# A change to a kernel

A Trainium2 kernel in Tile. Each change is traced through the code before it is run; then its result is given, and at the end why.

## The inputs

From the reference program:

~~~python
D_MODEL = 1024
BATCH = 1
SEQ = 256
DEPTH = 1
DEC_BATCH = 1
DEC_SEQ = 1024
PAST_LEN = 128
SSD_WIDTH = D_MODEL
SSD_HEADDIM = 64
SSD_HEADS = SSD_WIDTH // SSD_HEADDIM
SSD_GROUPS = 2
SSD_HPG = SSD_HEADS // SSD_GROUPS
SSD_STATE = 128
SSD_CHUNK = 128
CONV_K = 5
CONV_CH = SSD_WIDTH + 2 * SSD_GROUPS * SSD_STATE
GLA_HEADS = 4
GLA_KEY = D_MODEL // 2
GLA_VAL = D_MODEL
GLA_DK = GLA_KEY // GLA_HEADS
GLA_DV = GLA_VAL // GLA_HEADS
GLA_LOWRANK = 16
GLA_GATE_NORM = 16.0
GLA_CHUNK = 64
MIX_WIDTH = SSD_WIDTH + GLA_VAL
IN_SIZES = (SSD_WIDTH, SSD_WIDTH, SSD_GROUPS * SSD_STATE, SSD_GROUPS * SSD_STATE, SSD_HEADS, SSD_HEADS,
            GLA_KEY, GLA_KEY, GLA_VAL, GLA_VAL, GLA_LOWRANK)
IN_PROJ = sum(IN_SIZES)
MEM_TOKENS = 256
MEM_HEADS = 4
MEM_HD = D_MODEL // MEM_HEADS
D_FF = 4 * D_MODEL
ALPHA = (2 * DEPTH) ** 0.25
BETA = (8 * DEPTH) ** -0.25
LN_EPS = 1e-5
RMS_EPS = 1e-5
kernel_name = "hybrid_ssd_gla_memory_encoder"
_first_inputs = setup_inputs
~~~

The reference program's inputs, by name, type and shape:

~~~text
x_prompt: float32 [1, 256, 1024]
x_sample: float32 [1, 1024, 1024]
mem_prompt: float32 [1, 256, 1024]
mem_sample: float32 [1, 256, 1024]
w_in: float32 [1, 1024, 5680]
conv_w: float32 [1, 5, 1536]
conv_b: float32 [1, 1536]
a_log_f: float32 [1, 16]
a_log_b: float32 [1, 16]
dt_bias_f: float32 [1, 16]
dt_bias_b: float32 [1, 16]
d_skip: float32 [1, 16]
ssd_norm_g: float32 [1, 1024]
w_gk_f: float32 [1, 16, 512]
b_gk_f: float32 [1, 512]
w_gk_b: float32 [1, 16, 512]
b_gk_b: float32 [1, 512]
gla_norm_g: float32 [1, 256]
w_out: float32 [1, 2048, 1024]
ln1_g: float32 [1, 1024]
ln1_b: float32 [1, 1024]
w_mq: float32 [1, 1024, 1024]
w_mk: float32 [1, 1024, 1024]
w_mv: float32 [1, 1024, 1024]
w_mo: float32 [1, 1024, 1024]
ln2_g: float32 [1, 1024]
ln2_b: float32 [1, 1024]
w_ff1: float32 [1, 1024, 4096]
w_ff2: float32 [1, 4096, 1024]
ln3_g: float32 [1, 1024]
ln3_b: float32 [1, 1024]
~~~

## The kernel

This version passes the check below. Parts that the changes do not touch are left out, as marked.

~~~python
from contextlib import ExitStack
import concourse.bass as bass
import concourse.tile as tile
from concourse import mybir
from concourse._compat import with_exitstack
from concourse.masks import make_identity
F32 = mybir.dt.float32
F32R = mybir.dt.float32r
BF16 = mybir.dt.bfloat16
U8 = mybir.dt.uint8
AF = mybir.ActivationFunctionType
ALU = mybir.AluOpType
PSUM = bass.MemoryType.PSUM
DRAM = bass.MemoryType.DRAM
P = 128
NT = 10
TOK = NT * P
SEQS = ((0, 2), (2, 10))
FIRST = {0, 2}
LAST = {1, 9}
D = 1024
KD = D // P
ALPHA = 2.0 ** 0.25
EPS = 1e-5
WIDTHS = ((0, 256), (256, 512), (768, 512))
NIO = 8
ATANH = [1.0 / (2 * i + 1) for i in range(1, 9)]
@with_exitstack
def encoder_layer(ctx: ExitStack, tc: tile.TileContext, A, out, hook=None):
    nc = tc.nc
    PE, DVE, ACT, POOL, SP = nc.tensor, nc.vector, nc.scalar, nc.gpsimd, nc.sync
    dram = ctx.enter_context(tc.tile_pool(name="dram", bufs=1, space=DRAM))
    cst = ctx.enter_context(tc.tile_pool(name="cst", bufs=1))
    ring = ctx.enter_context(tc.tile_pool(name="ring", bufs=1))
    psum = ctx.enter_context(tc.tile_pool(name="psum", bufs=8, space=PSUM))
    ctx.enter_context(tc.manual_schedule(engines={mybir.EngineType.PE}))
    S = {}
    def scratch(name, shape):
        S[name] = dram.tile(shape, F32, name=name)
        return S[name]
# ... lines 41 to 59 left out
    d_x2 = scratch("d_x2", [NT, P, D])
    d_h = scratch("d_h", [16, P, 7, 640])
    ident = cst.tile([P, P], F32, name="ident")
    make_identity(nc, ident)
    nhalf = cst.tile([P, 1], F32, name="nhalf")
    DVE.memset(nhalf, -0.5)
    def pst(name="ps"):
        return psum.tile([P, 512], F32, tag="ps", name=name)
    def f32(ap):
        return ap.bitcast(F32)
    def pool_of(e, name, bufs=1, side=None):
        return e.enter_context(tc.tile_pool(name=name, bufs=bufs, reuse_waits="tile", side=side))
    gmix = cst.tile([P, 16], F32, name="gmix")
    def load_raw(src):
        raw = ring.tile([P, D], F32, tag="raw", name="raw", bufs=2)
        SP.dma_start(raw, src)
        return raw
    spare = []
    early_raw = []
    def wsplit(src, gain, in_spare, eng=DVE):
        raw = early_raw.pop(0) if early_raw else load_raw(src)
        w = (spare[0] if in_spare else ring).tile([P, 2, D], F32R, tag="w", name="w", bufs=spare[1] if in_spare else 6)
        if gain is None:
            ACT.activation(w[:, 0], raw, AF.Copy)
            eng.tensor_tensor(w[:, 1], raw, f32(w[:, 0]), op=ALU.subtract)
        else:
            ACT.activation(w[:, 0], raw, AF.Copy, scale=gain)
            DVE.scalar_tensor_tensor(out=w[:, 1], in0=raw, scalar=gain, in1=f32(w[:, 0]),
                                     op0=ALU.mult, op1=ALU.subtract)
        return w
# ... lines 90 to 100 left out
    def ahead(n):
        while len(ready) < min(used[0] + n, len(specs)):
            sp = specs[len(ready)]
            if sp[2] and not spare:
                return
            ready.append(wsplit(*sp))
    def weights(n, more=2):
        ahead(n + more)
        used[0] += n
        return ready[used[0] - n:used[0]]
    def ch_major(w, xh, xl, spans):
        return ch_majors([w], xh, xl, spans)[0]
    def ch_majors(ws, xh, xl, spans):
        pss = [[pst() for _ in spans] for _ in ws]
        for k in range(KD):
            for w, ps in zip(ws, pss):
                wv = w.rearrange("p s (k c) -> p s k c", k=KD)
                for i, (s, xx) in enumerate(((0, xh), (0, xl), (1, xh))):
                    for t, (o, n) in zip(ps, spans):
                        PE.matmul(t[:, :n], wv[:, s, k, :], xx[k][:, o:o + n],
                                  start=(k == 0 and i == 0), stop=(k == KD - 1 and i == 2))
        return pss
    def tok_major(ws, xh, xl, t):
        return tok_majors(ws, xh, xl, [t])[0]
    def tok_majors(ws, xh, xl, ts):
        pss = [pst() for _ in ts]
        for k in range(KD):
            wv = ws[k // 2].rearrange("p s (k c) -> p s k c", k=2)
            for t, ps in zip(ts, pss):
                sl = slice(t * P, (t + 1) * P)
                for i, (xx, s) in enumerate(((xh, 0), (xh, 1), (xl, 0))):
                    PE.matmul(ps, xx[k][:, sl], wv[:, s, k % 2, :],
                              start=(k == 0 and i == 0), stop=(k == KD - 1 and i == 2))
        return pss
    def transpose_split(src, th, tl, t):
        for h in range(2):
            ps = pst()
            for j in range(4):
                k = 4 * h + j
                PE.transpose(ps[:, j * P:(j + 1) * P], src[:, k * P:(k + 1) * P], ident)
            hv = th[:, 4 * h:4 * h + 4, t * P:(t + 1) * P]
            lv = tl[:, 4 * h:4 * h + 4, t * P:(t + 1) * P]
            pv = ps.rearrange("p (k c) -> p k c", k=4)
            ACT.activation(hv, pv, AF.Copy)
            DVE.tensor_tensor(lv, pv, f32(hv), op=ALU.subtract)
    def layer_norm(pool, r, gb, o):
        st = pool.tile([P, 2, 6], F32, tag="lnst", name="lnst")
        for h in range(2):
            DVE.bn_stats(st[:, h, :], r[:, h * 512:(h + 1) * 512])
        mv = pool.tile([P, 2], F32, tag="lnmv", name="lnmv")
        DVE.bn_aggr(mv, st)
        rs = pool.tile([P, 1], F32, tag="lnrs", name="lnrs")
        POOL.tensor_scalar_add(rs, mv[:, 1:2], EPS)
        POOL.tensor_tensor(rs, rs, nhalf, op=ALU.pow)
        DVE.scalar_tensor_tensor(out=r, in0=r, scalar=mv[:, 0:1], in1=gb[:, 0], op0=ALU.subtract, op1=ALU.mult)
        DVE.scalar_tensor_tensor(out=o, in0=r, scalar=rs, in1=gb[:, 1], op0=ALU.mult, op1=ALU.add)
    def rms_scale(pool, ss, n, width, eps):
        POOL.tensor_scalar(ss, ss, 1.0 / width, eps, op0=ALU.mult, op1=ALU.add)
        POOL.tensor_tensor(ss, ss, nhalf.to_broadcast([P, n]), op=ALU.pow)
    def parted(pool, src, tag, bufs, eng=None):
        t = pool.tile([P, 2, src.shape[-1]], F32R, tag=tag, name=tag, bufs=bufs)
        ACT.activation(t[:, 0], src, AF.Copy)
        (eng or DVE).tensor_tensor(t[:, 1], src, f32(t[:, 0]), op=ALU.subtract)
        return t
    def mm3(ps, a, b, start=True, stop=True):
        for i, (p, q) in enumerate(((0, 0), (0, 1), (1, 0))):
            PE.matmul(ps, a[:, p], b[:, q], start=start and i == 0, stop=stop and i == 2)
    esc = ExitStack()
    sc = pool_of(esc, "sc", side="right")
    tokT = {n: sc.tile([P, NT, 2, 16], F32, name=n) for n in ("dtT", "acsT", "wdT", "eaT", "aclT")}
    dec = sc.tile([P, 2, 16, NT], F32, name="dec")
    gmid = sc.tile([P, 2, 4, NT], F32, name="gmid")
    gend = sc.tile([P, 2, 4, NT], F32, name="gend")
    grat = sc.tile([P, 2, 4, NT], F32, name="grat")
    dskip = sc.tile([P, 16], F32, name="dskip")
    e1 = ExitStack()
    p1 = pool_of(e1, "p1")
    xh = p1.tile([P, KD, TOK], F32R, name="xh")
    xl = p1.tile([P, KD, TOK], F32R, name="xl")
# ... lines 180 to 183 left out
    def t5(name, dt=F32):
        return w5.tile([P, 1284], dt, tag="t5", name=name, bufs=11)
    reset = w5.tile([P, TOK + 1], BF16, name="reset")
    DVE.memset(reset, 1.0)
    DVE.memset(reset[:, 0:TOK + 1:P], 0.0)
    small = w5.tile([P, 2 + 12 * 6], F32, name="small")
# ... lines 190 to 192 left out
    wgk = w5.tile([96, 2, 4, P], F32R, name="wgk")
    lrT = w5.tile([96, TOK], F32R, name="lrT")
# ... lines 195 to 198 left out
        raw = t5("xraw")
# ... lines 200 to 211 left out
    ps, first = ch_majors(weights(2), xhk, xlk, WIDTHS)
# ... lines 213 to 225 left out
    H = slice(64, 128)
    for d in range(2):
        SP.dma_start(d_u[d], u[64 + 32 * d:80 + 32 * d, :TOK])
    Q = TOK // 4
# ... lines 230 to 239 left out
        DVE.tensor_scalar(r, e, 2.0, None, op0=ALU.add)
        DVE.reciprocal(r, r)
        DVE.tensor_tensor(s, e, r, op=ALU.mult)
        DVE.tensor_tensor(r, s, s, op=ALU.mult)
# ... lines 244 to 246 left out
        DVE.scalar_tensor_tensor(out=p, in0=p, scalar=1.0, in1=s, op0=ALU.add, op1=ALU.mult)
        DVE.tensor_scalar(uq, uq, 0.0, None, op0=ALU.max)
        DVE.scalar_tensor_tensor(out=p, in0=p, scalar=2.0, in1=uq, op0=ALU.mult, op1=ALU.add)
# ... lines 250 to 252 left out
    def dt_path():
        e_, r_, s_ = (t5(n) for n in ("dte", "dtr", "dts"))
        e, r, p = (t[H, :TOK] for t in (e_, r_, p_))
        nega = w5.tile([P, 1], F32, name="nega")
        ACT.activation(nega, alog, AF.Exp)
        DVE.tensor_scalar(nega, nega, -1.0, None, op0=ALU.mult)
        DVE.tensor_scalar(e, p, nega[H], None, op0=ALU.mult)
# ... lines 260 to 266 left out
        for d, (lo, at) in enumerate(((64, P - 1), (96, 0))):
# ... lines 268 to 272 left out
        DVE.tensor_tensor(r, r, p, op=ALU.mult)
# ... lines 274 to 324 left out
    def defer(n, f):
        later.append([n, f])
    def run_later():
        todo = []
        for e in later[:]:
            e[0] -= 1
            if e[0] == 0:
                later.remove(e)
                todo.append(e[1])
        for f in todo:
            f()
# ... lines 336 to 348 left out
    def ratios():
        for d in range(2):
            for s0, s1 in SEQS:
                if d == 0:
                    a, b = slice(s0 + 1, s1), slice(s0, s1 - 1)
                else:
                    a, b = slice(s0, s1 - 1), slice(s0 + 1, s1)
                o = grat[:, d, :, b]
                POOL.tensor_tensor(o, gend[:, d, :, b], gmid[:, d, :, b], op=ALU.subtract)
                POOL.tensor_tensor(o, o, gmid[:, d, :, a], op=ALU.add)
                ACT.activation(o, o, AF.Exp, scale=1.0 / 16.0)
    defer(3, ratios)
    NV = 4
    ws = weights(4)
    for t in range(NV):
        ps = tok_major(ws, xhk, xlk, t)
# ... lines 365 to 369 left out
    ub = [w5.tile([P, 1288], F32, name=f"ub{i}") for i in range(2)]
    for t in ub:
        POOL.memset(t, 0.0)
    OFF = {0: 2, 256: 262, 768: 774}
    def conv(b, t):
        acc = t5("cacc")
# ... lines 376 to 381 left out
        for o, (lo, n) in ((0, (0, 256)), (256, (260, 1024))):
            DVE.scalar_tensor_tensor(out=acc[:, o:o + n], in0=s[:, lo:lo + n], scalar=1.0, in1=acc[:, lo:lo + n],
                                     op0=ALU.add, op1=ALU.mult)
        sv = acc[:, :TOK].rearrange("p (c l) -> p c l", c=NT)
        if b >= 8:
            SP.dma_start(d_bc[:, :, b - 8, :].rearrange("c p l -> p c l"), sv)
        if b < 10:
            defer(3 if b < 2 else 2, lambda: conv_transposed(b, sv))
    def conv_transposed(b, sv):
        xt = t5("cxt")
        for c0, cn in ((0, 4), (4, 4), (8, 2)):
            ps = pst()
            for i in range(cn):
                PE.transpose(ps[:, i * P:(i + 1) * P], sv[:, c0 + i, :], ident)
            ACT.activation(xt[:, c0 * P:(c0 + cn) * P], ps[:, :cn * P], AF.Copy)
        dst = d_x[:, :, b * P:(b + 1) * P] if b < 8 else d_bt[:, :, b - 8, :]
        ACT.dma_start(dst.rearrange("c p l -> p c l"), xt[:, :TOK].rearrange("p (c l) -> p c l", c=NT))
    for b in range(12):
        ps = ch_major(weights(1)[0], xhk, xlk, WIDTHS)
# ... lines 401 to 407 left out
    ws = weights(4)
# ... lines 409 to 414 left out
    dfac = io.tile([P, NT, 16], F32, name="dfac")
    def load_io(src, name):
        t = io.tile([P, D], F32, tag="io", name=name, bufs=NIO)
        if src is not None:
            SP.dma_start(t, src)
        return t
    def ssd_load(c):
        b = {"x": load_io(d_x[c], "x")}
        b["cc"] = io.tile([P, 2, P], F32, tag="cc", name="cc", bufs=2)
        SP.dma_start(b["cc"], d_bc[c, :, 2:4])
        if c not in LAST:
            b["hb"] = load_io(d_hb[c], "hb")
            b["bt"] = io.tile([P, 2, P], F32, tag="bt", name="bt", bufs=2)
            SP.dma_start(b["bt"], d_bt[c])
        b["mt"] = [load_io(d_m[c][:, 8 * g:8 * g + 8], "mt") for g in range(2)]
        b["z"] = load_io(d_z[c], "z")
        return b
    eb = ExitStack()
    pb = pool_of(eb, "pb", 2)
    def ssd_xw(pool, c, d, xt):
        xw = (io.tile([P, D], F32, tag="io", name="xw", bufs=NIO) if pool is None else
              pool.tile([P, D], F32, tag="xw", name="xw", bufs=1)).rearrange("p (h e) -> p h e", h=16)
        POOL.tensor_tensor(xw, xt.rearrange("p (h e) -> p h e", h=16),
                           tokT["wdT"][:, c, d, :, None].to_broadcast([P, 16, 64]), op=ALU.mult)
        return xw.rearrange("p h e -> p (h e)")
    def ssd_state(pool, tag, bufs, c, d, h, xw, bt, parts=None):
        hn = pool.tile([P, D], F32, tag=tag, name="hs", bufs=bufs)
# ... lines 442 to 456 left out
    def gla_kT(pool, kk):
        ps = pst()
        for h in range(4):
            PE.transpose(ps[:, h * P:(h + 1) * P], kk[:, h, :], ident)
        return parted(pool, ps, "kT", 1)
    def gla_state(pool, tag, bufs, c, d, g, kT, v, inplace=False):
        gn = g if inplace and g is not None else pool.tile([P, D], F32, tag=tag, name="gs", bufs=bufs)
# ... lines 464 to 478 left out
    def back_load(c):
        xt = load_io(d_x[c], "bx")
        bt = pb.tile([P, 2, P], F32, tag="bb", name="bb")
        SP.dma_start(bt, d_bt[c])
        v = load_io(d_v[c], "bv")
        kk = pb.tile([P, 4, P], F32, tag="bk", name="bk")
        SP.dma_start(kk, d_qk[c, :, 3])
        return xt, bt, v, kk
# ... lines 487 to 506 left out
    mlow = pb.tile([P, P], F32, name="mlow", bufs=1)
    SP.dma_start(mlow, A["mlow"])
    low = pb.tile([P, P], U8, name="low", bufs=1)
    DVE.tensor_tensor(low, mlow, ident, op=ALU.subtract)
    def prepare():
        def load(c, g):
            rows = []
            for d in range(2):
                t = pb.tile([P, 8, P], F32, tag=f"row{d}", name=f"row{d}", bufs=2 - d)
                SP.dma_start(t, d_acs[c, d, 8 * g:8 * g + 8][None].to_broadcast([P, 8, P]))
                rows.append(t)
            return rows
        todo = [(c, g) for c in range(NT) for g in range(2)]
        nxt = load(0, 0)
        for i, (c, g) in enumerate(todo):
            if g == 0:
                bc = pb.tile([P, 4, P], F32, tag="bc", name="bc", bufs=1)
                SP.dma_start(bc, d_bc[c])
                yield
                cb = pb.tile([P, 2, P], F32, tag="cb", name="cb")
                cd = pb.tile([P, 2], F32, tag="cd", name="cd")
# ... lines 528 to 567 left out
    def ssd_diag(c, b, y, tmp):
        ss = io.tile([P, 2], F32, tag="ss", name="ss", bufs=2)
# ... lines 570 to 584 left out
    def early(name, n):
        return pb.tile([P, 8, P], F32, tag="row1", name=name, bufs=1).rearrange("p h l -> p (h l)")[:, :512]
    prep, back = prepare(), backward()
    cnt = 0
    EARLY = 50
    for cb in range(6):
# ... lines 591 to 594 left out
        for t in range(0 if cb else NV, NT):
# ... lines 596 to 601 left out
            ev = pb.tile([P, 512], F32, tag="ev", name="ev")
# ... lines 603 to 626 left out
    es = ExitStack()
    spare[:] = pool_of(es, "spare"), 3
    def project(mT, ws):
        ps = [pst(), pst()]
        for k in range(KD):
            for i, (a, s) in enumerate(((0, 0), (0, 1), (1, 0))):
                for j in range(2):
                    PE.matmul(ps[j], mT[:, a, k, :], ws[k][:, s, j * 512:(j + 1) * 512],
                              start=(k == 0 and i == 0), stop=(k == KD - 1 and i == 2))
        return ps
# ... lines 637 to 640 left out
    def turn(mix):
        mT = mx.tile([P, 2, KD, P], F32R, tag="mT", name="mT", bufs=1)
        transpose_split(mix, mT[:, 0], mT[:, 1], 0)
        return mT
    def ssd_out(c, mT):
        xr = mx.tile([P, D], F32, tag="acc", name="xr")
        SP.dma_start(xr, A["x"][c])
        ps = project(mT, wo)
        for j in range(2):
            sl = slice(j * 512, (j + 1) * 512)
            DVE.scalar_tensor_tensor(out=xr[:, sl], in0=xr[:, sl], scalar=ALPHA, in1=ps[j],
                                     op0=ALU.mult, op1=ALU.add)
        SP.dma_start(d_acc[c], xr)
    def late(name, n):
        return q2.tile([P, 512], F32, tag=name, name=name, bufs=n)
# ... lines 656 to 658 left out
    for c in range(NT):
        b, nxt = nxt, ssd_load(c + 1) if c + 1 < NT else None
        xw = xw_next if not c else ssd_xw(q2, c, 0, b["x"]) if c not in LAST else None
        if c:
            y = mx.tile([P, D], F32, tag="y", name="y", bufs=3)
# ... lines 664 to 681 left out
    gb1 = q3.tile([P, 2, D], F32, name="gb1", bufs=1)
    SP.dma_start(gb1, A["ln"][0][None].to_broadcast([P, 2, D]))
    mlow = q3.tile([P, P], F32, name="mlow3", bufs=1)
    SP.dma_start(mlow, A["mlow"])
    low = q3.tile([P, P], U8, name="low", bufs=1)
    DVE.tensor_tensor(low, mlow, ident, op=ALU.subtract)
    dmul = q3.tile([P, P], F32, name="dmul", bufs=1)
    SP.dma_start(dmul, A["dmul"])
    def gla_load(c):
        b = {"qk": [load_io(d_qk[c][:, 2 * d:2 * d + 2], "qk").rearrange("p (a h l) -> p a h l", a=2, h=4)
                    for d in range(2)],
             "v": load_io(d_v[c], "v")}
        if c not in LAST:
            b["gb"] = load_io(d_gb[c], "gb")
        return b
    def gla_att(b):
        att = q3.tile([P, 4, P], F32, tag="att", name="att", bufs=1)
        pa = [pst(), pst()]
        for d in range(2):
            for h in range(4):
                PE.matmul(pa[d][:, h * P:(h + 1) * P], b["qk"][d][:, 1, h, :], b["qk"][d][:, 0, h, :],
                          start=True, stop=True)
        DVE.tensor_tensor(att, pa[0].rearrange("p (h l) -> p h l", h=4), dmul[:, None, :].to_broadcast([P, 4, P]),
                          op=ALU.mult)
        DVE.copy_predicated(att, low[:, None, :].to_broadcast([P, 4, P]), pa[1].rearrange("p (h l) -> p h l", h=4))
        return parted(q3, att.rearrange("p h l -> p (h l)"), "attp", 1)
    def gla_o(b, att, gf):
        o = mx.tile([P, D], F32, tag="y", name="o", bufs=3)
        ss = q3.tile([P, 4], F32, tag="gss", name="gss")
        for hh in range(2):
# ... lines 712 to 721 left out
            for j in range(2):
                h = 2 * hh + j
                sq = q3.tile([P, 256], F32, tag="gsq", name="gsq", bufs=1)
# ... lines 725 to 732 left out
    def gla_out(c, mT):
        acc = mx.tile([P, D], F32, tag="acc", name="acc")
        SP.dma_start(acc, d_acc[c])
        ps = project(mT, wo)
        for j in range(2):
            sl = slice(j * 512, (j + 1) * 512)
            DVE.tensor_tensor(acc[:, sl], ps[j], acc[:, sl], op=ALU.add)
        layer_norm(q3, acc, gb1, acc)
        SP.dma_start(d_x1[c], acc)
# ... lines 742 to 744 left out
    for c in range(NT):
        b, nxt = nxt, gla_load(c + 1) if c + 1 < NT else None
        b["g"] = q3.tile([P, D], F32, tag="g", name="g", bufs=1)
# ... lines 748 to 770 left out
    ahead(1)
    esc.close()
    epm = ExitStack()
    pm = pool_of(epm, "pm", side="right")
    mh = pm.tile([P, KD, 512], F32R, name="mh")
    ml = pm.tile([P, KD, 512], F32R, name="ml")
    mhk = [mh[:, k, :] for k in range(KD)]
    mlk = [ml[:, k, :] for k in range(KD)]
    for j in range(4):
        hv, lv = (m[:, 2 * j:2 * j + 2, :].rearrange("p k l -> p (k l)") for m in (mh, ml))
        raw = pm.tile([P, D], F32, tag="xt", name="mraw", bufs=2)
        SP.dma_start(raw, A["memT"][j])
        ACT.activation(hv, raw, AF.Copy)
        DVE.tensor_tensor(lv, raw, f32(hv), op=ALU.subtract)
    mT = turn(prev)
    w_mk = weights(1, 0)
    x1_raw = {}
    def x1_load(t):
        x1_raw[t] = pm.tile([P, D], F32, tag="xt", name="xt", bufs=2)
        SP.dma_start(x1_raw[t], d_x1[t])
# ... lines 791 to 793 left out
    gla_out(NT - 1, mT)
    e3.close()
    emx.close()
    es.close()
    es = ExitStack()
    spare[:] = pool_of(es, "spare"), 2
    ek = ExitStack()
    pk = pool_of(ek, "pk")
    KT = pk.tile([P, 2, KD, 256], F32R, tag="KT", name="KT")
    V = pk.tile([P, 2, D], F32, tag="V", name="V")
    e4 = ExitStack()
    p4 = pool_of(e4, "p4")
    xh = p4.tile([P, KD, TOK], F32R, name="x1h")
    xl = p4.tile([P, KD, TOK], F32R, name="x1l")
    xhk = [xh[:, k, :] for k in range(KD)]
    xlk = [xl[:, k, :] for k in range(KD)]
    def x1_tile(t):
        transpose_split(x1_raw.pop(t), xh, xl, t)
        if t + 2 < NT:
            x1_load(t + 2)
    for b in range(KD):
        ps, = ch_major(weights(1)[0], mhk, mlk, ((0, 512),)) if b else (k_first,)
        ACT.activation(KT[:, 0, b, :], ps[:, 256:512], AF.Copy)
        DVE.tensor_tensor(KT[:, 1, b, :], ps[:, 256:512], f32(KT[:, 0, b, :]), op=ALU.subtract)
        st = p4.tile([P, 512], F32, tag="kst", name="kst", bufs=2)
        ACT.activation(st[:, 0:256], ps[:, 0:256], AF.Copy)
# ... lines 820 to 822 left out
    def mem_v(ws, cb, t, st):
        ps = tok_major(ws, mhk, mlk, t)
        sl = slice(cb * 512, (cb + 1) * 512)
        if t >= 2:
            ACT.activation(V[:, t - 2, sl], ps, AF.Copy)
        else:
            ACT.activation(st, ps, AF.Copy)
            ACT.dma_start(d_vm[:, t, sl], st)
    ws = weights(4)
    for t in range(4):
        mem_v(ws, 0, t, p4.tile([P, 512], F32, tag="kst", name="kst", bufs=2) if t < 2 else None)
        x1_tile(6 + t)
    for b in range(KD):
        ps = ch_major(weights(1)[0], xhk, xlk, WIDTHS)
        for pt, (o, n) in zip(ps, WIDTHS):
            st = p4.tile([P, 512], F32, tag="kst", name="kst", bufs=2)
# ... lines 839 to 844 left out
    gb2 = p7.tile([P, 2, D], F32, name="gb2", bufs=1)
    q_p = f32(p7.tile([P, 2, D], F32R, tag="qp", name="q_p", bufs=1))
    def load_q(t):
        src = d_q[t].rearrange("p k l -> p (k l)")
        if t < 2:
            SP.dma_start(q_p[:, t], src)
            return q_p[:, t]
        return parted(p7, load_raw(src), "qp", 1)
    def scores(qt, t):
        mx = p7.tile([P, 4], F32, tag="mx", name="mx")
        sm = p7.tile([P, 4], F32, tag="sm", name="sm")
        p = p7.tile([P, 4, 256], F32, tag="p", name="p", bufs=1)
# ... lines 857 to 878 left out
    def p_turned(p):
        pT = p7.tile([P, 8, P], F32, tag="pT", name="pT", bufs=1)
        for hh in range(2):
            ps = pst()
            for j in range(4):
                i = 4 * hh + j
                PE.transpose(ps[:, j * P:(j + 1) * P], p[:, i // 2, (i % 2) * P:(i % 2 + 1) * P], ident)
            ACT.activation(pT[:, 4 * hh:4 * hh + 4].rearrange("p a l -> p (a l)"), ps, AF.Copy)
        return pT
    def attend(pT, v):
        oT = p7.tile([P, 2, KD, P], F32R, tag="oT", name="oT", bufs=1)
# ... lines 890 to 902 left out
    def att_out(t, oT):
        r = p7.tile([P, D], F32, tag="r", name="r") if t < 8 else late[:, t - 8]
        SP.dma_start(r, d_x1[t])
        ps = [pst(), pst()]
        for k in range(KD):
            for i, (a, s) in enumerate(((0, 0), (0, 1), (1, 0))):
                for j in range(2):
                    PE.matmul(ps[j], oT[:, a, k, :], wm[k][:, s, j * 512:(j + 1) * 512],
                              start=(k == 0 and i == 0), stop=(k == KD - 1 and i == 2))
        for j in range(2):
            sl = slice(j * 512, (j + 1) * 512)
            DVE.scalar_tensor_tensor(out=r[:, sl], in0=r[:, sl], scalar=ALPHA, in1=ps[j], op0=ALU.mult, op1=ALU.add)
        layer_norm(p7, r, gb2, r)
        SP.dma_start(d_x2[t], r)
        return r
    p, oT, x2 = {}, {}, {}
    ws = weights(4)
    qt = load_q(0)
    kt_p = f32(p7.tile([P, 2, KD, P], F32R, tag="oT", name="kt_p", bufs=1)).rearrange("p s k l -> p (s k l)") \
        .rearrange("p (k m) -> p k m", k=KD)
    SP.dma_start(kt_p, d_kt)
    for t in range(4):
# ... lines 925 to 927 left out
        mem_v(ws, 1, t, p7.tile([P, D], F32, tag="r", name="vst")[:, :512] if t < 2 else None)
    v_p = [p7.tile([P, D], F32, tag="r", name="v_p") for _ in range(2)]
    for m in range(2):
        SP.dma_start(v_p[m], d_vm[:, m])
    epm.close()
    e9 = ExitStack()
    px = pool_of(e9, "px", side="right")
    xp = {n: px.tile([P, 2, 4, 512], F32R, name=n) for n in ("X11", "X12")}
    sr = {n: px.tile([P, 4, 512], F32, tag="sr", name=n, bufs=5) for n in ("S2", "S1", "S3", "X22", "S4")}
    pl = pool_of(e9, "pl", side="right")
    late = pl.tile([P, 2, D], F32, tag="late", name="late", bufs=1)
    def x2_turned(src, t):
        sl = slice((t // 2) * P, (t // 2 + 1) * P)
        pss = []
        for h in range(2):
            ps = pst()
            for j in range(4):
                k = 4 * h + j
                PE.transpose(ps[:, j * P:(j + 1) * P], src[:, k * P:(k + 1) * P], ident)
            pss.append(ps.rearrange("p (k c) -> p k c", k=4))
        if t % 2 == 0:
            for ps, n, m in zip(pss, ("X11", "X12"), ("S3", "S4")):
                ACT.activation(xp[n][:, 0, :, sl], ps, AF.Copy)
                DVE.tensor_tensor(xp[n][:, 1, :, sl], ps, f32(xp[n][:, 0, :, sl]), op=ALU.subtract)
                ACT.activation(sr[m][:, :, sl], ps, AF.Copy)
        else:
            x22, s1, s2, s3, s4 = (sr[n][:, :, sl] for n in ("X22", "S1", "S2", "S3", "S4"))
            ACT.activation(x22, pss[1], AF.Copy)
            DVE.tensor_tensor(s1, pss[0], x22, op=ALU.add)
            POOL.tensor_tensor(s2, s1, s3, op=ALU.subtract)
            DVE.tensor_tensor(s3, s3, pss[0], op=ALU.subtract)
            POOL.tensor_tensor(s4, s4, s2, op=ALU.subtract)
    for t in range(NT + 2):
        if 1 <= t <= NT:
            pT = p_turned(p.pop(t - 1))
        if t < NT:
            if t:
# ... lines 965 to 969 left out
            if t == 0:
                ahead(4)
                SP.dma_start(gb2, A["ln"][1][None].to_broadcast([P, 2, D]))
        if 2 <= t:
            x2[t - 2] = att_out(t - 2, oT.pop(t - 2))
        if 1 <= t <= NT:
            oT[t - 1] = attend(pT, v_p if t < 3 else (V[:, 0], V[:, 1]))
        if t == NT:
            early_raw.extend([load_raw(A["w_ff1"][i]) for i in range(2)])
        if 3 <= t < 11:
            x2_turned(x2.pop(t - 3), t - 3)
    e6.close()
    ek.close()
    es.close()
    NF = 16
    ea = ExitStack()
    pa = pool_of(ea, "pa")
    for n in ("X22", "S4", "S2", "S1", "S3"):
        xp[n] = pa.tile([P, 4, 512], F32R, name=n + "h")
    for n in ("X11", "X12"):
        xp[n] = xp[n][:, 0], xp[n][:, 1]
    ab = [pa.tile([P, 4, 640], F32, name=f"a{i}") for i in (1, 0)][::-1]
    xe = pa.tile([P, 2, KD, 256], F32R, name="x89")
    s2l = pa.tile([P, 4, 512], F32R, name="S2l")
    def ring_w():
        return ring.tile([P, 2, D], F32R, tag="w", name="w", bufs=6)
    def split_into(w, raw):
        ACT.activation(w[:, 0], raw, AF.Copy)
        DVE.tensor_tensor(w[:, 1], raw, f32(w[:, 0]), op=ALU.subtract)
    def split(raw):
        w = ring_w()
        split_into(w, raw)
        return w
    def w1_ready(j):
        a, b = (early_raw.pop(0) if early_raw else load_raw(A["w_ff1"][2 * j + i]) for i in range(2))
        wa = split(a)
        lo, hi = slice(0, 512), slice(512, 1024)
        t2 = pa.tile([P, 512], F32, tag="t2", name="t2", bufs=1)
        w2 = ring_w()
        split_into(w2[:, :, hi], b[:, lo])
        DVE.tensor_tensor(a[:, lo], b[:, lo], a[:, lo], op=ALU.subtract)
        DVE.tensor_tensor(t2, b[:, hi], a[:, lo], op=ALU.subtract)
        split_into(w2[:, :, lo], t2)
        DVE.tensor_tensor(a[:, hi], a[:, hi], t2, op=ALU.subtract)
        wt = split(a)
        DVE.tensor_tensor(b[:, lo], b[:, hi], b[:, lo], op=ALU.subtract)
        wb = split(b)
        return {"W11": (wa, 0), "W12": (w2, 512), "W21": (wa, 512), "T2": (w2, 0), "T1": (wt, 0), "T4": (wt, 512),
                "T3": (wb, 0), "W22": (wb, 512)}
    def prod(ps, w, x, start, stop):
        (wt, o), (xh, xl) = w, xp[x]
        for k in range(4):
            for i, (s, xx) in enumerate(((0, xh), (0, xl), (1, xh))):
                PE.matmul(ps, wt[:, s, o + k * P:o + (k + 1) * P], xx[:, k, :],
                          start=start and k == 0 and i == 0, stop=stop and k == 3 and i == 2, skip_group_check=True)
    def plain(ws):
        ps = pst()
        for j, names in enumerate((("W11", "W21"), ("W12", "W22"))):
            for k in range(KD):
                wt, o = ws[names[k // 4]]
                for i, (s, x) in enumerate(((0, 0), (0, 1), (1, 0))):
                    PE.matmul(ps[:, j * 256:(j + 1) * 256], wt[:, s, o + k % 4 * P:o + (k % 4 + 1) * P], xe[:, x, k, :],
                              start=k == 0 and i == 0, stop=k == KD - 1 and i == 2)
        return ps
    def x89_turned():
        for t in range(2):
            for h in range(2):
                ps = pst()
                for j in range(4):
                    k = 4 * h + j
                    PE.transpose(ps[:, j * P:(j + 1) * P], late[:, t, k * P:(k + 1) * P], ident)
                pv = ps.rearrange("p (k c) -> p k c", k=4)
                hv, lv = (xe[:, s, 4 * h:4 * h + 4, t * P:(t + 1) * P] for s in range(2))
                ACT.activation(hv, pv, AF.Copy)
                DVE.tensor_tensor(lv, pv, f32(hv), op=ALU.subtract)
    SLOT = {"H11": 0, "S3": 1, "H12": 2, "H22": 3, "S1": 4, "S2": 5, "S4": 6}
    def x_split(n):
        hi, lo = xp[n], s2l if n == "S2" else px.tile([P, 4, 512], F32R, tag="sr", name=n + "l", bufs=5)
        xp[n] = hi, lo
        ACT.activation(hi, sr[n], AF.Copy)
        DVE.tensor_tensor(lo, sr[n], f32(hi), op=ALU.subtract)
    def ff1(j, ws):
        a = ab[j % 2]
        m = slice(0, 512)
        first = j == 0
        def rest():
            ACT.activation(a[:, :, 512:640], plain(ws).rearrange("p (a l) -> p a l", a=4), AF.Relu)
        if j == NF - 1:
            rest()
        X, Y, Z = pst(), pst(), pst()
        prod(X, ws["W11"], "X11", True, True)
        ACT.activation(a[:, 1, m], X, AF.Copy)
        if first:
            x_split("S1")
        prod(Y, ws["T2"], "S2", True, True)
        DVE.tensor_tensor(a[:, 2, m], Y, a[:, 1, m], op=ALU.add)
        if first:
            x_split("S3")
        prod(Z, ws["T1"], "S1", True, True)
        if first:
            x89_turned()
        prod(Y, ws["T3"], "S3", False, True)
        DVE.tensor_tensor(a[:, 3, m], Y, a[:, 1, m], op=ALU.add)
        DVE.tensor_tensor(a[:, 3, m], Z, a[:, 3, m], op=ALU.add)
        if first:
            x_split("X22")
        prod(X, ws["W21"], "X12", False, True)
        ACT.activation(a[:, 0, m], X, AF.Relu)
        prod(Y, ws["T4"], "X22", False, True)
        DVE.tensor_tensor(a[:, 1, m], Y, a[:, 1, m], op=ALU.add)
        if first:
            x_split("S4")
        prod(Z, ws["W22"], "S4", False, True)
        DVE.tensor_tensor(a[:, 2, m], Z, a[:, 2, m], op=ALU.add)
        if j < NF - 1:
            rest()
    def ff1_end(j):
        a = ab[j % 2]
        m = slice(0, 512)
        for i in (3, 1, 2):
            ACT.activation(a[:, i, m], a[:, i, m], AF.Relu)
        for i in (0, 2):
            flat = a[:, i:i + 2].rearrange("p a l -> p (a l)")
            ACT.activation(flat, flat, AF.Square)
        sv = pl.tile([P, 3, 640], F32, tag="late", name="sv", bufs=1)
        DVE.tensor_tensor(sv[:, 0], a[:, 1], a[:, 3], op=ALU.add)
        DVE.tensor_tensor(a[:, 1], a[:, 0], a[:, 1], op=ALU.subtract)
        DVE.tensor_tensor(sv[:, 1], sv[:, 0], a[:, 0], op=ALU.subtract)
        DVE.tensor_tensor(sv[:, 2], a[:, 2], sv[:, 1], op=ALU.subtract)
        SP.dma_start(d_h[j, :, 0:4], a)
        SP.dma_start(d_h[j, :, 4:7], sv)
    ws = w1_ready(0)
    x_split("S2")
    for j in range(NF):
        ff1(j, ws)
        if j:
            ff1_end(j - 1)
        if j + 1 < NF:
            ws = w1_ready(j + 1)
    ff1_end(NF - 1)
    ea.close()
    e9.close()
    eb = ExitStack()
    pb = pool_of(eb, "pb8")
    NU = NF // 2
    w2v = A["w_ff2"].rearrange("(u f b) p d -> u b p f d", u=NU, f=2)
    acc = [pb.tile([P, D], F32, name=f"acc{t}") for t in range(NT)]
    gb3 = pb.tile([P, 2, D], F32, name="gb3")
    pb.tile([P, 512], F32, name="gap")
    def h_raw(slot, u):
        raw = pb.tile([P, 2, 640], F32, tag="hr", name="hr", bufs=2)
        SP.dma_start(raw, d_h[2 * u:2 * u + 2, :, slot].rearrange("f p l -> p f l"))
        return raw
    def h_split(raw, t):
        ACT.activation(t[:, 0], raw, AF.Copy)
        DVE.tensor_tensor(t[:, 1], raw, f32(t[:, 0]), op=ALU.subtract)
        return t
    def hh_tile(n=640):
        return pb.tile([P, 2, 2, 640], F32R, tag="hh", name="hh", bufs=3)[:, :, :, :n]
    kept = {}
    def held(early):
        return pb.tile([P, 2, 512], F32, tag=f"kept{int(early)}", name="kept", bufs=(12, 4)[early])
    def loaded(t, u, b, d):
        SP.dma_start(t, w2v[u, b, :, :, d * 512:(d + 1) * 512])
        return t
    def passing():
        return pb.tile([P, 2, 512], F32, tag="w2", name="w2", bufs=2)
    def minus(o, a, b):
        DVE.tensor_tensor(o, a, b, op=ALU.subtract)
    def w2_ready(i, u):
# ... lines 1140 to 1158 left out
        else:
            src = loaded(passing(), u, 1, 0)
        return split(src.rearrange("p f d -> p (f d)"))
    ORDER = ((5, "S1", False, (1, 1)), (3, "S4", True, (0, 1)), (1, "H11", False, (0, 0)), (6, "S2", True, (0, 1)),
             (7, "S3", True, (1, 1)), (4, "H22", True, (1, 0)), (2, "H12", False, (0, 0)))
    begun = set()
    def gather(to, q, ps):
        o = acc[2 * q + to[0]][:, to[1] * 512:(to[1] + 1) * 512]
        if (to, q) in begun:
            DVE.tensor_tensor(o, ps, o, op=ALU.add)
        else:
            begun.add((to, q))
            DVE.scalar_tensor_tensor(out=o, in0=o, scalar=ALPHA, in1=ps, op0=ALU.mult, op1=ALU.add)
    def finish(t, last=False):
        r = acc[t]
        st = pb.tile([P, 2, 6], F32, tag="lnst", name="lnst", bufs=2)
        for h in (1, 0):
            DVE.bn_stats(st[:, h, :], r[:, h * 512:(h + 1) * 512])
        mv = pb.tile([P, 2], F32, tag="lnmv", name="lnmv", bufs=2)
        DVE.bn_aggr(mv, st)
        rs = pb.tile([P, 1], F32, tag="lnrs", name="lnrs", bufs=2)
        POOL.tensor_scalar_add(rs, mv[:, 1:2], EPS)
        POOL.tensor_tensor(rs, rs, nhalf, op=ALU.pow)
        parts = [slice(i * 512, (i + 1) * 512) for i in range(2)] if last else [slice(0, D)]
        for sl in parts:
            DVE.scalar_tensor_tensor(out=r[:, sl], in0=r[:, sl], scalar=mv[:, 0:1], in1=gb3[:, 0, sl],
                                     op0=ALU.subtract, op1=ALU.mult)
        for sl in parts:
            DVE.scalar_tensor_tensor(out=r[:, sl], in0=r[:, sl], scalar=rs, in1=gb3[:, 1, sl],
                                     op0=ALU.mult, op1=ALU.add)
            SP.dma_start(out[t][:, sl], r[:, sl])
    def mms(ps, h, w, f, q, start, stop):
        for i, (a, b) in enumerate(((0, 0), (0, 1), (1, 0))):
            PE.matmul(ps, h[:, a, f, q * P:(q + 1) * P], w[:, b, f * 512:(f + 1) * 512],
                      start=start and i == 0, stop=stop and i == 2, skip_group_check=True)
    steps = [(o, u) for o in ORDER for u in range(NU)]
    made = []
    def make():
        if len(made) == len(steps):
            return
        (i, n, _, _), u = steps[len(made)]
        raw = h_raw(SLOT[n], u)
        w = w2_ready(i, u)
        if i != 2 or u < 2:
            h, e = h_split(raw, hh_tile()), None
        else:
            h = h_split(raw[:, :, 0:384], hh_tile(384))
            e = h_split(raw[:, :, 384:640], pb.tile([P, 2, 2, 256], F32R, tag="kept0", name="he", bufs=12))
        made.append((h, w, e))
    make()
    make()
    for s, ((i, n, on, to), u) in enumerate(steps):
        h, w, e = made[s]
        if u == 0 and not on:
            pss = [pst() for _ in range(5)]
        for f in range(2):
            for q in range(5 if e is None else 3):
                mms(pss[q], h, w, f, q, not on and u == 0 and f == 0, u == NU - 1 and f == 1)
        if u == NU - 1:
            for q in range(5 if i != 2 else 3):
                gather(to, q, pss[q])
            if i == 4:
                for q in range(5):
                    finish(2 * q + 1)
            if i == 2:
                for q in range(3):
                    finish(2 * q)
        make()
        if s == 1:
            for t in range(NT):
                SP.dma_start(acc[t], d_x2[t])
            SP.dma_start(gb3, A["ln"][2][None].to_broadcast([P, 2, D]))
    for q in (3, 4):
        for u in range(2, NU):
            h, w, e = made[len(steps) - NU + u]
            for f in range(2):
                mms(pss[q], e, w, f, q - 3, False, u == NU - 1 and f == 1)
        gather(to, q, pss[q])
        finish(2 * q, q == 4)
    eb.close()
    if hook is not None:
        hook(S)
def layout(inputs):
# ... lines 1242 to 1246 left out
    w = a["w_in"]
    z, xs, bm, cm, dtf, dtb, q, k, v, g, lr = np.split(
        w, np.cumsum([1024, 1024, 256, 256, 16, 16, 512, 512, 1024, 1024])[:], axis=1)
    def ch(m):
        n = m.shape[1] // P
        return np.ascontiguousarray(m.reshape(KD, P, n, P).transpose(2, 1, 0, 3)).reshape(n, P, KD * P)
    def tok(m):
        n = m.shape[1] // 512
        return np.ascontiguousarray(m.reshape(KD // 2, 2, P, n, 512).transpose(3, 0, 2, 1, 4)).reshape(n, KD // 2, P, 1024)
# ... lines 1256 to 1295 left out
def kernel(**inputs):
# ... lines 1297 to 1301 left out
    A = {
        k: nc.dram_tensor(f"in_{k}", v.shape, mybir.dt.from_np(v.dtype), kind="ExternalInput").ap()
        for k, v in arrays.items()
    }
    out = nc.dram_tensor("out", [NT, P, D], F32, kind="ExternalOutput").ap()
# ... lines 1307 to 1312 left out
~~~

## The check

Each version is built for the chip and then run in the instruction-level simulator with its race detector on. The run must end, and the outputs must be finite and agree with the reference within bounds. A version can fail by a data race, a semaphore race, a deadlock, NaN or inf, wrong values, a read of memory that it has not written, or a refusal by the build. The simulator fills memory that was never written with NaN and refuses most reads of bytes that still belong to an earlier tile. Tile gives a tile its slot at its first write; tiles of one tag take their slots in the order in which the code first writes them, while other ready work may be reordered; a deadlock over slots is found when the kernel is built. The race detector takes semaphore waits and drains, with what follows from them, as order. Queue order serves between TensorE's matmuls and transposes, except in the row-tile case below; on another engine it does not order a compute instruction's write after an earlier compute instruction's read, whatever the distance. It also counts as data races, when nothing orders them, two engines on one PSUM bank and 32-partition quadrant, reads included; two matmuls from different row tiles of one tiling mode into one bank and quadrant; and two Pool instructions in which different Q7 cores both read or both write the same 16 partitions, the cores being counted from each operand's start partition. A wait on an engine's compute instruction covers its earlier compute instructions. Most reads of SBUF or PSUM bytes last written under another tensor's name are refused, padding included.

## Change 1, to the kernel above

~~~diff
--- before.py
+++ after.py
@@ -795,12 +795,12 @@
     e3.close()
     emx.close()
     es.close()
-    es = ExitStack()
-    spare[:] = pool_of(es, "spare"), 2
     ek = ExitStack()
     pk = pool_of(ek, "pk")
     KT = pk.tile([P, 2, KD, 256], F32R, tag="KT", name="KT")
     V = pk.tile([P, 2, D], F32, tag="V", name="V")
+    es = ExitStack()
+    spare[:] = pool_of(es, "spare"), 2
     e4 = ExitStack()
     p4 = pool_of(e4, "p4")
     xh = p4.tile([P, KD, TOK], F32R, name="x1h")
@@ -936,6 +936,7 @@
     sr = {n: px.tile([P, 4, 512], F32, tag="sr", name=n, bufs=5) for n in ("S2", "S1", "S3", "X22", "S4")}
     pl = pool_of(e9, "pl", side="right")
     late = pl.tile([P, 2, D], F32, tag="late", name="late", bufs=1)
+    t2 = pl.tile([P, 512], F32, name="t2")
     def x2_turned(src, t):
         sl = slice((t // 2) * P, (t // 2 + 1) * P)
         pss = []
@@ -957,6 +958,35 @@
             POOL.tensor_tensor(s2, s1, s3, op=ALU.subtract)
             DVE.tensor_tensor(s3, s3, pss[0], op=ALU.subtract)
             POOL.tensor_tensor(s4, s4, s2, op=ALU.subtract)
+    def ring_w():
+        return ring.tile([P, 2, D], F32R, tag="w", name="w", bufs=6)
+    def split_into(w, raw):
+        ACT.activation(w[:, 0], raw, AF.Copy)
+        DVE.tensor_tensor(w[:, 1], raw, f32(w[:, 0]), op=ALU.subtract)
+    def split(raw):
+        w = ring_w()
+        split_into(w, raw)
+        return w
+    def w1_ready(j):
+        a, b = (early_raw.pop(0) if early_raw else load_raw(A["w_ff1"][2 * j + i]) for i in range(2))
+        wa = split(a)
+        lo, hi = slice(0, 512), slice(512, 1024)
+        w2 = ring_w()
+        split_into(w2[:, :, hi], b[:, lo])
+        DVE.tensor_tensor(a[:, lo], b[:, lo], a[:, lo], op=ALU.subtract)
+        DVE.tensor_tensor(t2, b[:, hi], a[:, lo], op=ALU.subtract)
+        split_into(w2[:, :, lo], t2)
+        DVE.tensor_tensor(a[:, hi], a[:, hi], t2, op=ALU.subtract)
+        wt = split(a)
+        DVE.tensor_tensor(b[:, lo], b[:, hi], b[:, lo], op=ALU.subtract)
+        wb = split(b)
+        return {"W11": (wa, 0), "W12": (w2, 512), "W21": (wa, 512), "T2": (w2, 0), "T1": (wt, 0), "T4": (wt, 512),
+                "T3": (wb, 0), "W22": (wb, 512)}
+    def x_split(n):
+        hi, lo = xp[n] if n == "S2" else (xp[n], px.tile([P, 4, 512], F32R, tag="sr", name=n + "l", bufs=5))
+        xp[n] = hi, lo
+        ACT.activation(hi, sr[n], AF.Copy)
+        DVE.tensor_tensor(lo, sr[n], f32(hi), op=ALU.subtract)
     for t in range(NT + 2):
         if 1 <= t <= NT:
             pT = p_turned(p.pop(t - 1))
@@ -978,44 +1008,25 @@
             early_raw.extend([load_raw(A["w_ff1"][i]) for i in range(2)])
         if 3 <= t < 11:
             x2_turned(x2.pop(t - 3), t - 3)
+        if t == NT:
+            xp["S2"] = [KT[:, i].rearrange("p k (a m) -> p (k a m)", a=2).rearrange("p (k m) -> p k m", k=4)
+                        for i in range(2)]
+            ws = w1_ready(0)
+            x_split("S2")
     e6.close()
-    ek.close()
     es.close()
     NF = 16
+    eab = ExitStack()
+    pab = pool_of(eab, "pab")
+    ab = [pab.tile([P, 4, 640], F32, name=f"a{i}") for i in (1, 0)][::-1]
+    sv = V.rearrange("p m d -> p (m d)")[:, 0:1920].rearrange("p (s l) -> p s l", s=3)
     ea = ExitStack()
     pa = pool_of(ea, "pa")
-    for n in ("X22", "S4", "S2", "S1", "S3"):
+    for n in ("S1", "S3", "X22", "S4"):
         xp[n] = pa.tile([P, 4, 512], F32R, name=n + "h")
     for n in ("X11", "X12"):
         xp[n] = xp[n][:, 0], xp[n][:, 1]
-    ab = [pa.tile([P, 4, 640], F32, name=f"a{i}") for i in (1, 0)][::-1]
-    xe = pa.tile([P, 2, KD, 256], F32R, name="x89")
-    s2l = pa.tile([P, 4, 512], F32R, name="S2l")
-    def ring_w():
-        return ring.tile([P, 2, D], F32R, tag="w", name="w", bufs=6)
-    def split_into(w, raw):
-        ACT.activation(w[:, 0], raw, AF.Copy)
-        DVE.tensor_tensor(w[:, 1], raw, f32(w[:, 0]), op=ALU.subtract)
-    def split(raw):
-        w = ring_w()
-        split_into(w, raw)
-        return w
-    def w1_ready(j):
-        a, b = (early_raw.pop(0) if early_raw else load_raw(A["w_ff1"][2 * j + i]) for i in range(2))
-        wa = split(a)
-        lo, hi = slice(0, 512), slice(512, 1024)
-        t2 = pa.tile([P, 512], F32, tag="t2", name="t2", bufs=1)
-        w2 = ring_w()
-        split_into(w2[:, :, hi], b[:, lo])
-        DVE.tensor_tensor(a[:, lo], b[:, lo], a[:, lo], op=ALU.subtract)
-        DVE.tensor_tensor(t2, b[:, hi], a[:, lo], op=ALU.subtract)
-        split_into(w2[:, :, lo], t2)
-        DVE.tensor_tensor(a[:, hi], a[:, hi], t2, op=ALU.subtract)
-        wt = split(a)
-        DVE.tensor_tensor(b[:, lo], b[:, hi], b[:, lo], op=ALU.subtract)
-        wb = split(b)
-        return {"W11": (wa, 0), "W12": (w2, 512), "W21": (wa, 512), "T2": (w2, 0), "T1": (wt, 0), "T4": (wt, 512),
-                "T3": (wb, 0), "W22": (wb, 512)}
+    xe = [pa.tile([P, KD, 256], F32R, name="x89")]
     def prod(ps, w, x, start, stop):
         (wt, o), (xh, xl) = w, xp[x]
         for k in range(4):
@@ -1028,26 +1039,24 @@
             for k in range(KD):
                 wt, o = ws[names[k // 4]]
                 for i, (s, x) in enumerate(((0, 0), (0, 1), (1, 0))):
-                    PE.matmul(ps[:, j * 256:(j + 1) * 256], wt[:, s, o + k % 4 * P:o + (k % 4 + 1) * P], xe[:, x, k, :],
+                    PE.matmul(ps[:, j * 256:(j + 1) * 256], wt[:, s, o + k % 4 * P:o + (k % 4 + 1) * P], xe[x][:, k, :],
                               start=k == 0 and i == 0, stop=k == KD - 1 and i == 2)
         return ps
     def x89_turned():
+        pss = []
         for t in range(2):
             for h in range(2):
                 ps = pst()
                 for j in range(4):
                     k = 4 * h + j
                     PE.transpose(ps[:, j * P:(j + 1) * P], late[:, t, k * P:(k + 1) * P], ident)
-                pv = ps.rearrange("p (k c) -> p k c", k=4)
-                hv, lv = (xe[:, s, 4 * h:4 * h + 4, t * P:(t + 1) * P] for s in range(2))
-                ACT.activation(hv, pv, AF.Copy)
-                DVE.tensor_tensor(lv, pv, f32(hv), op=ALU.subtract)
+                pss.append((t, h, ps.rearrange("p (k c) -> p k c", k=4)))
+        xe.append(pl.tile([P, KD, 256], F32R, tag="late", name="x89l", bufs=1))
+        for t, h, pv in pss:
+            hv, lv = (x[:, 4 * h:4 * h + 4, t * P:(t + 1) * P] for x in xe)
+            ACT.activation(hv, pv, AF.Copy)
+            DVE.tensor_tensor(lv, pv, f32(hv), op=ALU.subtract)
     SLOT = {"H11": 0, "S3": 1, "H12": 2, "H22": 3, "S1": 4, "S2": 5, "S4": 6}
-    def x_split(n):
-        hi, lo = xp[n], s2l if n == "S2" else px.tile([P, 4, 512], F32R, tag="sr", name=n + "l", bufs=5)
-        xp[n] = hi, lo
-        ACT.activation(hi, sr[n], AF.Copy)
-        DVE.tensor_tensor(lo, sr[n], f32(hi), op=ALU.subtract)
     def ff1(j, ws):
         a = ab[j % 2]
         m = slice(0, 512)
@@ -1060,7 +1069,11 @@
         prod(X, ws["W11"], "X11", True, True)
         ACT.activation(a[:, 1, m], X, AF.Copy)
         if first:
+            W = pst()
+            prod(W, ws["W21"], "X12", True, True)
             x_split("S1")
+            DVE.tensor_tensor(a[:, 0, m], W, a[:, 1, m], op=ALU.add)
+            ACT.activation(a[:, 0, m], a[:, 0, m], AF.Relu)
         prod(Y, ws["T2"], "S2", True, True)
         DVE.tensor_tensor(a[:, 2, m], Y, a[:, 1, m], op=ALU.add)
         if first:
@@ -1073,8 +1086,9 @@
         DVE.tensor_tensor(a[:, 3, m], Z, a[:, 3, m], op=ALU.add)
         if first:
             x_split("X22")
-        prod(X, ws["W21"], "X12", False, True)
-        ACT.activation(a[:, 0, m], X, AF.Relu)
+        if not first:
+            prod(X, ws["W21"], "X12", False, True)
+            ACT.activation(a[:, 0, m], X, AF.Relu)
         prod(Y, ws["T4"], "X22", False, True)
         DVE.tensor_tensor(a[:, 1, m], Y, a[:, 1, m], op=ALU.add)
         if first:
@@ -1091,31 +1105,26 @@
         for i in (0, 2):
             flat = a[:, i:i + 2].rearrange("p a l -> p (a l)")
             ACT.activation(flat, flat, AF.Square)
-        sv = pl.tile([P, 3, 640], F32, tag="late", name="sv", bufs=1)
         DVE.tensor_tensor(sv[:, 0], a[:, 1], a[:, 3], op=ALU.add)
         DVE.tensor_tensor(a[:, 1], a[:, 0], a[:, 1], op=ALU.subtract)
         DVE.tensor_tensor(sv[:, 1], sv[:, 0], a[:, 0], op=ALU.subtract)
         DVE.tensor_tensor(sv[:, 2], a[:, 2], sv[:, 1], op=ALU.subtract)
         SP.dma_start(d_h[j, :, 0:4], a)
         SP.dma_start(d_h[j, :, 4:7], sv)
-    ws = w1_ready(0)
-    x_split("S2")
     for j in range(NF):
         ff1(j, ws)
         if j:
             ff1_end(j - 1)
         if j + 1 < NF:
             ws = w1_ready(j + 1)
-    ff1_end(NF - 1)
     ea.close()
     e9.close()
     eb = ExitStack()
-    pb = pool_of(eb, "pb8")
+    pb = pool_of(eb, "pb8", side="right")
     NU = NF // 2
     w2v = A["w_ff2"].rearrange("(u f b) p d -> u b p f d", u=NU, f=2)
-    acc = [pb.tile([P, D], F32, name=f"acc{t}") for t in range(NT)]
-    gb3 = pb.tile([P, 2, D], F32, name="gb3")
-    pb.tile([P, 512], F32, name="gap")
+    gb3 = []
+    acc = []
     def h_raw(slot, u):
         raw = pb.tile([P, 2, 640], F32, tag="hr", name="hr", bufs=2)
         SP.dma_start(raw, d_h[2 * u:2 * u + 2, :, slot].rearrange("f p l -> p f l"))
@@ -1181,10 +1190,10 @@
         POOL.tensor_tensor(rs, rs, nhalf, op=ALU.pow)
         parts = [slice(i * 512, (i + 1) * 512) for i in range(2)] if last else [slice(0, D)]
         for sl in parts:
-            DVE.scalar_tensor_tensor(out=r[:, sl], in0=r[:, sl], scalar=mv[:, 0:1], in1=gb3[:, 0, sl],
+            DVE.scalar_tensor_tensor(out=r[:, sl], in0=r[:, sl], scalar=mv[:, 0:1], in1=gb3[0][:, 0, sl],
                                      op0=ALU.subtract, op1=ALU.mult)
         for sl in parts:
-            DVE.scalar_tensor_tensor(out=r[:, sl], in0=r[:, sl], scalar=rs, in1=gb3[:, 1, sl],
+            DVE.scalar_tensor_tensor(out=r[:, sl], in0=r[:, sl], scalar=rs, in1=gb3[0][:, 1, sl],
                                      op0=ALU.mult, op1=ALU.add)
             SP.dma_start(out[t][:, sl], r[:, sl])
     def mms(ps, h, w, f, q, start, stop):
@@ -1207,6 +1216,14 @@
         made.append((h, w, e))
     make()
     make()
+    gb3.append(pb.tile([P, 2, D], F32, name="gb3"))
+    ff1_end(NF - 1)
+    eab.close()
+    ek.close()
+    el = ExitStack()
+    pacc = pool_of(el, "pacc")
+    acc.extend([pacc.tile([P, D], F32, name=f"acc{t}") for t in range(NT)])
+    done = []
     for s, ((i, n, on, to), u) in enumerate(steps):
         h, w, e = made[s]
         if u == 0 and not on:
@@ -1218,16 +1235,17 @@
             for q in range(5 if i != 2 else 3):
                 gather(to, q, pss[q])
             if i == 4:
-                for q in range(5):
-                    finish(2 * q + 1)
+                done = [2 * q + 1 for q in range(5)]
             if i == 2:
                 for q in range(3):
                     finish(2 * q)
         make()
-        if s == 1:
-            for t in range(NT):
-                SP.dma_start(acc[t], d_x2[t])
-            SP.dma_start(gb3, A["ln"][2][None].to_broadcast([P, 2, D]))
+        if 1 <= s <= NT:
+            SP.dma_start(acc[s - 1], d_x2[s - 1])
+        if s == NT:
+            SP.dma_start(gb3[0], A["ln"][2][None].to_broadcast([P, 2, D]))
+        if done:
+            finish(done.pop(0))
     for q in (3, 4):
         for u in range(2, NU):
             h, w, e = made[len(steps) - NU + u]
@@ -1235,6 +1253,7 @@
                 mms(pss[q], e, w, f, q - 3, False, u == NU - 1 and f == 1)
         gather(to, q, pss[q])
         finish(2 * q, q == 4)
+    el.close()
     eb.close()
     if hook is not None:
         hook(S)
~~~

### Trace

1. The hunks in order.
 - Pools: `pk` (KT, V) is opened below `es` (spare, 2 slots) on the left.
 - `pl` gains a fixed `t2`, 2 KiB.
 - `ring_w`, `split_into`, `split`, `w1_ready` and `x_split` move up. `x_split("S2")` now takes a ready hi/lo pair.
 - At `t == NT`, `xp["S2"]` becomes two views of KT, and `w1_ready(0)` and `x_split("S2")` are issued there.
 - `ek.close()` is deferred. `ab` goes to a new pool `pab`, `sv` becomes a view of V, and `xe` becomes a list whose second part takes tag `late`.
 - `plain` and `x89_turned` use that list. All four transposed PSUM tiles are now held before the copies.
 - `ff1` at j = 0 uses a fourth bank `W` for W21·X12.
 - `ff1_end(15)` moves behind two `make()` calls. `pb8` goes to the right side.
 - `gb3` and `acc` are created late, `acc` in `pacc` on the left.
 - The ten `acc` loads are spread over steps 1 to 10, gb3's load sits at step 10, and the `finish` calls for i = 4 are spread too.

2. Pool order. Left stack: pk, spare, then p4 or p7. Closing `e6`, `es` leaves pk on top; then pab, then pa. `ea.close()`, `eab.close()`, `ek.close()` come in stack order, and pacc follows. On the right `e9` closes pl and then px, then pb8 opens. The nesting is consistent.

3. Space in the first FF phase. New left: KT 16384 + V 8192 + ab 20480 + four hi tiles 32768 + xe 8192 = 86016. New right: X11/X12 32768 + sr 40960 + late 8192 + t2 2048 = 83968. Sum 169984. Old: pa was 40960 + 20480 + 16384 + 8192 + 2048 = 88064, and right was 81920, sum 169984. The totals are equal.

4. Space in the second FF phase. pb8 by printed tiles: hr 10240, hh 30720, kept0 49152, kept1 16384, w2 8192, gb3 8192 = 122880. With pk + pab = 45056 this gives 167936, below the 169984 of step 3, apart from the small norm tiles of a few hundred bytes. The attention phase gains 2048 for t2, but p7's full total cannot be formed because `scores` and `attend` are partly left out.

5. Can `w1_ready(0)` at t = 10 deadlock? It needs four `w` slots of the ring while `wm` is still read by `att_out(9)` at t = 11. The ACT write of `wa` waits for a slot; `att_out(9)` needs PE, DVE and `oT[9]`, which t = 10 already produced by `attend(9)`. No PE instruction before `att_out(9)` reads the new weights, and ready ACT/DVE work may pass a waiting write. The raws are the two in `early_raw`, and no later `load_raw` occurs before they are consumed. No cycle appears.

6. Is KT free and S2 complete? `scores` last runs for t = 9, so its KT reads are traced before the write of `hi`. `x2_turned(7)` at t = 10 completes `sr["S2"]` just before. Each `KT[:, i]` has 8·256 = 2048 elements, viewed as [P, 4, 512], matching `sr["S2"]`. The write and the later reads are all under KT's name. This closes on `ACT.activation(hi, sr[n], AF.Copy)`.

7. V as `sv`: 2·1024 = 2048 elements, of which 1920 = 3·640 are used. All three rows are written by DVE before `SP.dma_start(d_h[j, :, 4:7], sv)`. `attend(9)`, V's last reader, is traced earlier. The next round's write to the same tile follows the DMA as a tracked dependency.

8. Tag `sr`: x_split(S2) frees S2's slot for S1l, S1's goes to S3l, S3's to X22l, X22's to S4l. Five slots suffice.

9. Tag `late`, one slot: `x89l` is first written after all 16 transposes have read `late`. Those transposes need four PSUM tiles held together. With X, Y, Z and W that is 8 of 8 slots, and W is also released by the DVE add into `a[:, 0, m]`. `plain` at j = 0 comes afterwards through `rest()`, so `xe[1]` exists. No cycle.

10. Is j = 0 arithmetic kept? a1 = X = W11·X11; a0 = W + a1, then Relu, which equals the old accumulated X. W starts its own bank with `start=True`, so its written bits are cleared over that bank only, in line with the Trainium skill's PSUM page. The later `a1 += Y` is traced after a0's read.

11. `ff1_end(15)` after two `make()` calls: the makes read d_h[0:2] and d_h[2:4], while ff1_end(15) writes d_h[15]. The first read of d_h[14:16] is for u = 7, traced later. `sv` no longer needs pl, and `ab` is still open.

12. The spread `acc` loads. `if 1 <= s <= NT: SP.dma_start(acc[s - 1], d_x2[s - 1])` stands after the gather and `make()` in the loop body. Trips by hand, with NU = NF // 2 = 8:
 - s = 0: (5, "S1"), u = 0, no load.
 - s = 1: loads acc[0].
 - s = 6: u = 6, loads acc[5].
 - s = 7: u = 7 = NU - 1, so `gather(to, q, pss[q])` runs for q = 0..4 with to = (1, 1), before acc[6] is loaded in the same trip.

13. What does that gather touch? `o = acc[2 * q + to[0]]` gives acc[1], acc[3], acc[5], acc[7], acc[9], columns 512:1024. `begun` is empty, so `scalar_tensor_tensor(out=o, in0=o, scalar=ALPHA, ...)` reads o. acc[1], acc[3] and acc[5] were loaded at s = 2, 4 and 6. acc[7] is loaded at s = 8 and acc[9] at s = 10. Could another line write them? Creation in `acc.extend([pacc.tile(...)])` writes nothing, and the old block that loaded all ten at s == 1 is removed.

14. Could reordering rescue it? Dependencies follow traced order: the DMA into acc[7] is a later write over bytes the gather writes, so it is ordered after the gather. The gather is acc[7]'s first access and gives it its slot. acc[7] starts 28672 bytes into pacc, over former pk/pab space; 24576 onward held an `ab` tile. Those bytes were last written under the ab tile's name, so the read of acc[7] is refused. If execution went on, the load would also wipe out the gathered product.

15. Remaining places: gb3's load at s = 10 precedes the first `finish`, which comes at i = 4, s = 47. Finishes of 1, 3, 5, 7, 9 run at s = 47 to 51, after the last odd-tile gather. `w2_ready` is partly left out and is not needed for the finding.

16. Weighing: pools, KT and V reuse, slots and PSUM close on the printed lines. The one certain fault is the gather at s = 7 reading acc[7] and acc[9] before any load, on every schedule. The forecast is a refused read of bytes still belonging to an earlier tile.

Verdict before the run: it reads memory that it has not written, or goes out of bounds (chance of passing: 4 in 100).

### Result

The version read memory that it had not written, or went out of bounds.

~~~text
RuntimeError: Attempt to read data for sbuf tensor acc7_15078 (id: 1335) accessed memory that's potentially conflicting with
  - a1_12168 (line 1021, id: 1213)
~~~

## Trying a fix

Steps 12 to 14 found this fault: at s = 7 the gather reads `acc7`, whose load is traced at s = 8. Its bytes, 28672 to 32768 of `pacc`, lie inside `a1`, 24576 to 34816, the message's other tile. All five odd loads must precede s = 7.

~~~diff
--- before.py
+++ after.py
@@ -1242,5 +1242,6 @@
         make()
         if 1 <= s <= NT:
-            SP.dma_start(acc[s - 1], d_x2[s - 1])
+            at = 2 * s - 1 if s <= 5 else 2 * s - 12
+            SP.dma_start(acc[at], d_x2[at])
         if s == NT:
             SP.dma_start(gb3[0], A["ln"][2][None].to_broadcast([P, 2, D]))
~~~

Steps 1 to 5 load tiles 1, 3, 5, 7 and 9 before the gather at s = 7; steps 6 to 10 load 0, 2, 4, 6 and 8 before the first even gather at s = 15. No space changes. The loads of 7 and 9 now wait earlier on the SP queue for `ff1_end(15)`, traced before them, so no cycle appears. The remaining risk is a second fault, in left-out lines of `w2_ready` or in the late finishes. Chance of passing: 85 in 100.

The patched version passed the check.

The run confirms that loading the odd tiles first cures the fault and shows no second one, though the patched version was not run on a chip. The ten loads stay spread over s = 1 to 10; only their order changes. The forecast's "7 and 9 now wait earlier on the SP queue for `ff1_end(15)`" holds directly for 7 only: by creation order tile 9 lies over `a0`, which `ff1_end(15)` does not touch, and its load is only written after that of 7, which need not fix the order of the two.

## Why change 1 failed

The rule that decides the case is the check's: most reads of SBUF or PSUM bytes last written under another tensor's name are refused, the gather's DVE read of `acc[7]` among them. Creating a tile writes nothing. Before the change, the block at `s == 1` loaded all ten tiles ahead of every gather.

By the code a chip would be harmed too (not run): the gather scales stale bytes, and the later load then overwrites that half, leaving unscaled `d_x2` without the first product.

The trace in hindsight. The forecast before the run was right. Steps 12 to 14 decided it and hold. The result confirms the earlier owner that step 14 predicted, an `ab` tile. Step 6, on the last `scores` call, and step 5, on the readers of `wm`, rest partly on left-out lines. The patched version keeps the reuse of KT and V, the `late` slot, the four held PSUM tiles and the late `ff1_end(NF - 1)`, so its pass settles those doubts for this check.

To carry over. When one block of loads is spread over loop steps, list the step at which each tile is loaded beside the step of its first read, following the consumer's index order (here odd tiles first), not the load index.
